# A change to a kernel

A Trainium2 kernel in Tile. Each change is traced through the code before it is run; then its result is given, and at the end why.

## The reference

~~~python
import jax, jax.numpy as jnp
from jax import lax
import numpy as np
D_MODEL = 2048
BATCH = 1
SEQ = 256
DEPTH = 1
FOX_HEADS = 8
FOX_HD = 128
FOX_WIDTH = FOX_HEADS * FOX_HD
Q_BLOCK = 128
MLSTM_HEADS = 4
MLSTM_DQK = 128
MLSTM_DV = 256
MLSTM_QK_WIDTH = MLSTM_HEADS * MLSTM_DQK
MLSTM_V_WIDTH = MLSTM_HEADS * MLSTM_DV
MLSTM_CHUNK = 64
D_FF = 5632
CONV_W = 3
EPS = 1e-6
OFF_FQ = 0
OFF_FK = OFF_FQ + FOX_WIDTH
OFF_FV = OFF_FK + FOX_WIDTH
OFF_FF = OFF_FV + FOX_WIDTH
OFF_MQ = OFF_FF + FOX_HEADS
OFF_MK = OFF_MQ + MLSTM_QK_WIDTH
OFF_MV = OFF_MK + MLSTM_QK_WIDTH
OFF_MO = OFF_MV + MLSTM_V_WIDTH
OFF_MI = OFF_MO + MLSTM_V_WIDTH
OFF_MF = OFF_MI + MLSTM_HEADS
OFF_GA = OFF_MF + MLSTM_HEADS
OFF_GM = OFF_GA + D_MODEL
D_IN = OFF_GM + D_MODEL
kernel_name = "hybrid_fox_mlstm_convffn"
def rmsnorm(x, g):
    x32 = x.astype(jnp.float32)
    y = x32 * lax.rsqrt(jnp.mean(x32 * x32, axis=-1, keepdims=True) + EPS)
    return (y * g.astype(jnp.float32)).astype(x.dtype)
def forgetting_attention(q, k, v, log_f):
    B, S, H, D = q.shape
    F = jnp.cumsum(log_f, axis=1).transpose(0, 2, 1)
    scale = D ** -0.5
    outs = []
    for blk in range(S // Q_BLOCK):
        q0, q1 = blk * Q_BLOCK, (blk + 1) * Q_BLOCK
        qb = q[:, q0:q1].astype(jnp.float32)
        kb = k[:, :q1].astype(jnp.float32)
        vb = v[:, :q1]
        logits = jnp.einsum('bqhd,bkhd->bhqk', qb, kb) * scale
        logits = logits + F[:, :, q0:q1, None] - F[:, :, None, :q1]
        q_pos = q0 + jnp.arange(Q_BLOCK)
        k_pos = jnp.arange(q1)
        causal = k_pos[None, :] <= q_pos[:, None]
        logits = jnp.where(causal, logits, -jnp.inf)
        p = jax.nn.softmax(logits, axis=-1)
        outs.append(jnp.einsum('bhqk,bkhd->bqhd', p.astype(vb.dtype), vb))
    return jnp.concatenate(outs, axis=1)
def mlstm_chunkwise(q, k, v, i_pre, log_f):
    B, S, H, DK = q.shape
    DV = v.shape[-1]
    L = MLSTM_CHUNK
    NC = S // L
    f32 = jnp.float32
    def chunks(a):
        return a.astype(f32).reshape(B, NC, L, H, a.shape[-1]).transpose(1, 0, 3, 2, 4)
    def gchunks(a):
        return a.astype(f32).reshape(B, NC, L, H).transpose(1, 0, 3, 2)
    qc = chunks(q) * (DK ** -0.5)
    kc, vc = chunks(k), chunks(v)
    ic, fc = gchunks(i_pre), gchunks(log_f)
    causal = jnp.tril(jnp.ones((L, L), dtype=bool))
    def step(carry, inp):
        C, n, m = carry
        qt, kt, vt, it, ft = inp
        b = jnp.cumsum(ft, axis=-1)
        dlog = b[..., :, None] - b[..., None, :] + it[..., None, :]
        dlog = jnp.where(causal, dlog, -jnp.inf)
        inter = b + m[..., None]
        m_row = jnp.maximum(inter, dlog.max(axis=-1))
        s = jnp.einsum('bhtd,bhsd->bhts', qt, kt) * jnp.exp(dlog - m_row[..., None])
        inter_w = jnp.exp(inter - m_row)
        num = inter_w[..., None] * jnp.einsum('bhtd,bhde->bhte', qt, C) + jnp.einsum('bhts,bhse->bhte', s, vt)
        den = inter_w * jnp.einsum('bhtd,bhd->bht', qt, n) + s.sum(axis=-1)
        h = num / jnp.maximum(jnp.abs(den), jnp.exp(-m_row))[..., None]
        bL = b[..., -1]
        w_log = bL[..., None] - b + it
        m_new = jnp.maximum(bL + m, w_log.max(axis=-1))
        decay = jnp.exp(bL + m - m_new)
        ws = jnp.exp(w_log - m_new[..., None])
        C_new = decay[..., None, None] * C + jnp.einsum('bhs,bhsd,bhse->bhde', ws, kt, vt)
        n_new = decay[..., None] * n + jnp.einsum('bhs,bhsd->bhd', ws, kt)
        return (C_new, n_new, m_new), h
    init = (jnp.zeros((B, H, DK, DV), f32), jnp.zeros((B, H, DK), f32), jnp.zeros((B, H), f32))
    _, hs = lax.scan(step, init, (qc, kc, vc, ic, fc))
    return hs.transpose(1, 0, 3, 2, 4).reshape(B, S, H, DV).astype(v.dtype)
def causal_dwconv(u, w, b):
    S = u.shape[1]
    up = jnp.pad(u, ((0, 0), (CONV_W - 1, 0), (0, 0)))
    out = b
    for j in range(CONV_W):
        out = out + up[:, j:j + S] * w[j]
    return out
def setup_inputs(seed: int = 0) -> dict:
    key = jax.random.key(seed)
    ks = jax.random.split(key, 20)
    nrm = lambda k, shape, s: jax.random.normal(k, shape, jnp.float32) * s
    L = DEPTH
    return {
        "x": nrm(ks[0], (BATCH, SEQ, D_MODEL), 1.0),
        "norm1_g": 1.0 + nrm(ks[1], (L, D_MODEL), 0.1),
        "w_in": nrm(ks[2], (L, D_MODEL, D_IN), D_MODEL ** -0.5),
        "fox_f_bias": jnp.linspace(1.0, 4.0, FOX_HEADS, dtype=jnp.float32)[None] + nrm(ks[3], (L, FOX_HEADS), 0.1),
        "q_norm_g": 1.0 + nrm(ks[4], (L, FOX_HD), 0.1),
        "k_norm_g": 1.0 + nrm(ks[5], (L, FOX_HD), 0.1),
        "m_i_bias": nrm(ks[6], (L, MLSTM_HEADS), 0.1),
        "m_f_bias": jnp.linspace(3.0, 6.0, MLSTM_HEADS, dtype=jnp.float32)[None] + nrm(ks[7], (L, MLSTM_HEADS), 0.1),
        "m_norm_g": 1.0 + nrm(ks[8], (L, MLSTM_HEADS, MLSTM_DV), 0.1),
        "w_proj_a": nrm(ks[9], (L, FOX_WIDTH, D_MODEL), FOX_WIDTH ** -0.5),
        "w_proj_m": nrm(ks[10], (L, MLSTM_V_WIDTH, D_MODEL), MLSTM_V_WIDTH ** -0.5),
        "w_out": nrm(ks[11], (L, D_MODEL, D_MODEL), D_MODEL ** -0.5),
        "norm2_g": 1.0 + nrm(ks[12], (L, D_MODEL), 0.1),
        "w_up": nrm(ks[13], (L, D_MODEL, 2 * D_FF), D_MODEL ** -0.5),
        "conv_w": nrm(ks[14], (L, CONV_W, 2 * D_FF), CONV_W ** -0.5),
        "conv_b": nrm(ks[15], (L, 2 * D_FF), 0.02),
        "w_down": nrm(ks[16], (L, D_FF, D_MODEL), D_FF ** -0.5),
    }
def reference(x, norm1_g, w_in, fox_f_bias, q_norm_g, k_norm_g, m_i_bias, m_f_bias,
              m_norm_g, w_proj_a, w_proj_m, w_out, norm2_g, w_up, conv_w, conv_b, w_down):
    B, S, _ = x.shape
    for l in range(DEPTH):
        h = rmsnorm(x, norm1_g[l])
        z = jnp.einsum('bsd,de->bse', h, w_in[l])
        fq = rmsnorm(z[..., OFF_FQ:OFF_FK].reshape(B, S, FOX_HEADS, FOX_HD), q_norm_g[l])
        fk = rmsnorm(z[..., OFF_FK:OFF_FV].reshape(B, S, FOX_HEADS, FOX_HD), k_norm_g[l])
        fv = z[..., OFF_FV:OFF_FF].reshape(B, S, FOX_HEADS, FOX_HD)
        f_logf = jax.nn.log_sigmoid((z[..., OFF_FF:OFF_MQ] + fox_f_bias[l]).astype(jnp.float32))
        a_out = forgetting_attention(fq, fk, fv, f_logf).reshape(B, S, FOX_WIDTH)
        mq = z[..., OFF_MQ:OFF_MK].reshape(B, S, MLSTM_HEADS, MLSTM_DQK)
        mk = z[..., OFF_MK:OFF_MV].reshape(B, S, MLSTM_HEADS, MLSTM_DQK)
        mv = z[..., OFF_MV:OFF_MO].reshape(B, S, MLSTM_HEADS, MLSTM_DV)
        m_o = jax.nn.sigmoid(z[..., OFF_MO:OFF_MI]).reshape(B, S, MLSTM_HEADS, MLSTM_DV)
        m_ipre = (z[..., OFF_MI:OFF_MF] + m_i_bias[l]).astype(jnp.float32)
        m_logf = jax.nn.log_sigmoid((z[..., OFF_MF:OFF_GA] + m_f_bias[l]).astype(jnp.float32))
        hm = mlstm_chunkwise(mq, mk, mv, m_ipre, m_logf)
        m_out = (rmsnorm(hm, m_norm_g[l]) * m_o).reshape(B, S, MLSTM_V_WIDTH)
        g_a = jax.nn.sigmoid(z[..., OFF_GA:OFF_GM])
        g_m = jax.nn.sigmoid(z[..., OFF_GM:D_IN])
        merged = (g_a * jnp.einsum('bse,ed->bsd', a_out, w_proj_a[l])
                  + g_m * jnp.einsum('bse,ed->bsd', m_out, w_proj_m[l]))
        x = x + jnp.einsum('bsd,de->bse', merged, w_out[l])
        h2 = rmsnorm(x, norm2_g[l])
        u = causal_dwconv(jnp.einsum('bsd,df->bsf', h2, w_up[l]), conv_w[l], conv_b[l])
        u_gate, u_val = u[..., :D_FF], u[..., D_FF:]
        x = x + jnp.einsum('bsf,fd->bsd', jax.nn.silu(u_gate) * u_val, w_down[l])
    return x
_drawn_inputs = setup_inputs
def setup_inputs(seed=0):
    import zlib
    import numpy as np
    out = dict(_drawn_inputs(seed))
    spreads = {}
    factors = {'q_norm_g': 3.284, 'k_norm_g': 2.945, 'm_i_bias': 200.0, 'conv_b': 4.05}
    for name, (base, spread) in spreads.items():
        noise = np.random.default_rng([zlib.crc32(name.encode()), seed]).standard_normal(out[name].shape)
        drawn = base * np.exp(spread * noise) if base else spread * noise
        out[name] = __import__('jax').numpy.asarray(drawn.astype(out[name].dtype))
    for name, factor in factors.items():
        out[name] = (out[name] * factor).astype(out[name].dtype)
    return out
~~~

## The kernel

This version passes the check below. Parts that the changes do not touch are left out, as marked.

~~~python
from contextlib import ExitStack
import numpy as np
import concourse.bass as bass
import concourse.tile as tile
from concourse import mybir
from concourse._compat import with_exitstack
from concourse.masks import make_causal_mask, make_identity, make_upper_triangular
F32 = mybir.dt.float32
F32R = mybir.dt.float32r
BF16 = mybir.dt.bfloat16
AF = mybir.ActivationFunctionType
ALU = mybir.AluOpType
AX = mybir.AxisListType
P = 128
D = 2048
S = 256
KD = D // P
FH, FD = 8, 128
MH, MDK, MDV = 4, 128, 256
FOXW = FH * FD
MW = MH * MDV
DFF = 5632
NF = DFF // P
EPS = 1e-6
BIG = 1e30
NG = 16
MOG = (348, 346, 346)
# ... lines 28 to 37 stand in the diff
    const = ctx.enter_context(tc.tile_pool(name="const", bufs=1))
    wpool = ctx.enter_context(tc.tile_pool(name="wpool", bufs=3))
    big = ctx.enter_context(tc.tile_pool(name="big", bufs=1))
    work = ctx.enter_context(tc.tile_pool(name="work", bufs=2))
    dram = ctx.enter_context(tc.tile_pool(name="dram", bufs=1, space=bass.MemoryType.DRAM))
    psacc = ctx.enter_context(tc.tile_pool(name="psacc", bufs=4, space=bass.MemoryType.PSUM))
    psaux = ctx.enter_context(tc.tile_pool(name="psaux", bufs=4, space=bass.MemoryType.PSUM))
    def acc_tile(name):
        return psacc.tile([P, 512], F32, tag="acc", name=name)
    def aux_tile(name):
# ... lines 48 to 54 stand in the diff
    def small(name, shape, bufs=4):
        return work.tile(shape, F32, tag=f"s_{name}", bufs=bufs, name=name)
# ... lines 57 to 63 stand in the diff
    for i in range(8):
        add_chunk(a["w_mog0"][i], 2 * (MOG[0] + MOG[1]))
    add_b(a["w_mog1"], MOG[2])
    def add_pairs(ap, patterns):
        for i, kind in enumerate("".join(patterns)):
            pieces = ("b", "b21", "t13", "t24") if kind == "S" else ("whole", "whole")
            add_chunk(ap[i], 2048, pieces)
    for name in ("w_fox", "w_mqk", "w_mv"):
        add_b(a[name], 512)
# ... lines 73 to 88 stand in the diff
        nc.sync.dma_start(raws[i][:, c], src[:, c])
    def split_sub(j):
        if j >= len(subs_of) or j in subs:
            return
        i, s, kind = subs_of[j]
        load_chunk(i)
        if j < KD:
            put(hT[j][:, 0, :], hT[j][:, 1, :], xT[j], cst[:, C_G1 + j : C_G1 + j + 1])
        n = 512 if kind == "b21" else chunks[i][1] // 2
        raw, sums = raws[i], s_tiles.get("sums")
        if kind == "whole":
# ... lines 100 to 108 stand in the diff
                raw[:, :512].unsqueeze(1).to_broadcast([P, 2, 512]),
                src.rearrange("p (i c) -> p i c", i=2), ALU.subtract,
            )
        elif kind == "b21":
            src = raw[:, 1536:]
            nc.vector.tensor_tensor(sums[:, 1024:1536], raw[:, 1024:1536], sums[:, :512], ALU.subtract)
        elif kind == "t13":
            src = sums[:, :1024]
            nc.vector.tensor_tensor(sums[:, 1536:], raw[:, 1536:], sums[:, 1024:1536], ALU.subtract)
        else:
            src = sums[:, 1024:]
        wh = wpool.tile([P, 1024], F32R, tag="wh", bufs=3, name=f"wh{j}")
        wl = wpool.tile([P, 1024], F32R, tag="wl", bufs=3, name=f"wl{j}")
        nc.scalar.activation(wh[:, :n], src, AF.Copy)
        nc.vector.tensor_tensor(wl[:, :n], src, wh[:, :n].bitcast(F32), ALU.subtract)
        subs[j] = (wh[:, :n], wl[:, :n])
    state = {"sub": 0}
    def next_sub(ahead=2):
        j = state["sub"]
        state["sub"] = j + 1
        i = subs_of[j][0]
        for c in range(i, i + 3):
            load_chunk(c)
        for q in range(j, j + ahead):
            split_sub(q)
        return subs.pop(j)
    tasks = []
    def run_tasks(n):
        for _ in range(min(n, len(tasks))):
            tasks.pop(0)()
# ... lines 139 to 145 stand in the diff
                out=lo, in0=src, scalar=scale, in1=hi.bitcast(F32), op0=ALU.mult, op1=ALU.subtract
            )
    def operand(name, n=KD):
        ts = [a8(f"{name}{i}", [4, 2, S], F32R) for i in range((n + 3) // 4)]
        return [ts[k // 4][:, k % 4] for k in range(n)], [
# ... lines 151 to 157 stand in the diff
        sv = scratch("sv", [P, n * P])
        s2, s3, s4 = (sv[:, i * P : (i + 1) * P] for i in range(3))
        s1 = sv[:, 3 * P :] if keep else a21
        nc.vector.tensor_tensor(s3, a21, a11, ALU.subtract)
        nc.vector.tensor_tensor(s1, a21, a22, ALU.add)
        nc.vector.tensor_tensor(s2, s1, a11, ALU.subtract)
        nc.vector.tensor_tensor(s4, a12, s2, ALU.subtract)
        put(dst[0], dst[1], sv)
    def mm(out, lhsT, rhs, start, stop):
        nc.tensor.matmul(out, lhsT, rhs, start=start, stop=stop)
    def product_b(outs, act, k, wh, wl, first, last):
        for tok in range(2):
            t = slice(tok * P, (tok + 1) * P)
            for o, w in zip(outs[tok], wh):
                mm(o, act[k][:, 1, t], w, first, False)
            for o, w in zip(outs[tok], wh):
                mm(o, act[k][:, 0, t], w, False, False)
            for o, w in zip(outs[tok], wl):
                mm(o, act[k][:, 0, t], w, False, last)
    def block_b(name, act, n_k, n, k0=0, per_chunk=1, pool=acc_tile):
        outs = [[pool(f"{name}_{tok}")[:, :n]] for tok in range(2)]
        for k in range(0, n_k, 2):
            wh, wl = next_sub()
            for q in range(2):
                ws = slice(q * n, (q + 1) * n)
# ... lines 183 to 194 left out
    def half_a(z, act, s, tasks_per_sub=1):
        wh, wl = next_sub()
        products_a(z, act, range(8 * s, 8 * s + 8), wh, wl, s == 0, s == 1)
        run_tasks(tasks_per_sub)
    def block_a(name, act, pool=acc_tile):
        z = pool(name)
        for s in range(2):
            half_a(z, act, s)
        return z
    def s_block(name, pairs, s_ops, pattern, pools, dst, add=True, per_piece=0):
        q = [[pools[0](f"{name}q{tok}{h}") for h in range(2)] for tok in range(2)]
        ps, late, left = {}, [], pattern.count("S")
        n_s = left
        def prod(out, x, w, c, first, last):
            wh, wl = w[0][:, c * 512 : (c + 1) * 512], w[1][:, c * 512 : (c + 1) * 512]
            mm(out, x[1], wh, first, False)
            mm(out, x[0], wh, False, False)
            mm(out, x[0], wl, False, last)
        def piece():
            w = next_sub(3)
            for _ in range(min(2, len(late))):
                late.pop(0)()
            run_tasks(per_piece)
            return w
        def tt(o, x, y):
            late.append(lambda: nc.vector.tensor_tensor(o, x, y, ALU.add))
        for m, kind in enumerate(pattern):
            def op(i, tok):
                t = slice(tok * P, (tok + 1) * P)
                return pairs[m][:, i, 0, t], pairs[m][:, i, 1, t]
            if kind == "p":
                last = m == len(pattern) - 1
                ws = [piece(), piece()] if last else []
                todo = (
                    [(i, tok, h) for h in range(2) for tok in range(2) for i in range(2)] if last
                    else [(i, tok, h) for i in range(2) for h in range(2) for tok in range(2)]
                )
                for i, tok, h in todo:
                    if i == len(ws):
                        ws.append(piece())
                    prod(q[tok][h], op(i, tok), ws[i], 1 - h, m == 0 and i == 0, last and i == 1)
# ... lines 236 to 245 stand in the diff
            w = piece()
            prod(ps[5], s1, w, 0, first, last)
            prod(ps[7], s3, w, 1, first, last)
            w = piece()
            prod(ps[6], s2, w, 0, first, last)
            prod(q[1][0], op(1, 1), w, 1, False, False)
            if not last:
                continue
            c11, c12, c21, c22 = (dst(tok, h) for tok in range(2) for h in range(2))
            u2 = scratch("u2", [P, 512])
            if add:
                u3 = scratch("u3", [P, 512])
                late.append(lambda: nc.scalar.activation(u2, ps[1], AF.Copy))
# ... lines 259 to 266 left out
            else:
                late.append(lambda: nc.scalar.activation(c11, ps[1], AF.Copy))
# ... lines 269 to 273 left out
            f()
        return q
    def halves_added(z):
        t = scratch("sum", [P, S], tag="u1k", bufs=5)
        nc.scalar.activation(t, z[:, S:], AF.Copy)
        nc.vector.tensor_tensor(t, t, z[:, :S], ALU.add)
        return t
    cst = const.tile([P, CST], F32, name="cst")
    rows = const.tile([P, NG], F32, name="rows")
# ... lines 283 to 289 stand in the diff
        )
        load_chunk(i, 0)
        load_chunk(i, 1)
    for i in range(4):
        load_first(i)
    warm = scratch("warm", [P, 512]).bitcast(BF16)[:, :512]
    nc.vector.memset(warm, 0.0)
    ps_warm = aux_tile("ps_warm")
    for _ in range(9):
        nc.tensor.matmul(ps_warm, warm[:, :P], warm, start=True, stop=True)
    first = small("first", [P, 1], 1)
    nc.vector.memset(first, 0.0)
    nc.scalar.activation(first, first, AF.Square)
    ident = const.tile([P, P], F32, name="ident")
    make_identity(nc, ident)
    identb = const.tile([P, P], BF16, name="identb")
    make_identity(nc, identb)
    upper = const.tile([P, P], F32, name="upper")
    make_upper_triangular(nc, upper)
    ones = const.tile([P, P], F32, name="ones")
    nc.gpsimd.memset(ones, 1.0)
    mhalf = const.tile([P, 8], F32, name="mhalf")
    nc.gpsimd.memset(mhalf, -0.5)
    mask_qk = const.tile([P, P], BF16, name="mask_qk")
    make_causal_mask(nc, mask_qk, mask_val=-BIG)
    mask_st = const.tile([P, P], BF16, name="mask_st")
# ... lines 316 to 320 left out
    sel = const.tile([3 * 32, FH, P], BF16, name="sel")
# ... lines 322 to 326 left out
        )
    nFT = const.tile([3 * 32, S], BF16, name="nFT")
    MT = const.tile([3 * 32, S], BF16, name="MT")
    nc.gpsimd.memset(MT, 0.0)
    def bf16_parts(parts, rest):
        for i, p in enumerate(parts):
            nc.vector.tensor_copy(p, rest)
            if i < 2:
                nc.vector.tensor_tensor(rest, rest, p, ALU.subtract)
# ... lines 336 to 357 stand in the diff
            nc.vector.tensor_scalar_mul(dg[:, tok * P : (tok + 1) * P], ident, r[:, tok : tok + 1])
        ps = aux_tile("ps_rb")
        mm(ps[:, :S], ones, dg, True, True)
        nc.scalar.activation(rb, ps[:, :S], AF.Copy)
    og = a8("og", [2, MW])
    g16 = const.tile([P, 2, NG], F32, name="g16")
    def gate_evac(z, n, at, c0):
        for tok in range(2):
            r = r1[:, tok : tok + 1]
            if c0:
                nc.vector.scalar_tensor_tensor(
                    out=g16[:, tok, :], in0=z[tok][:, :NG], scalar=r, in1=rows, op0=ALU.mult,
# ... lines 370 to 375 stand in the diff
        for i in range(4, 8) if k == 0 else ():
# ... lines 377 to 386 stand in the diff
    gate_evac(z2, MOG[2], MOG[0] + MOG[1] - NG, 0)
    at4 = const.tile([P, 2, MH], F32, name="at4")
    em = const.tile([P, 2, MH], F32, name="em")
    logf = const.tile([P, 2, 12], F32, name="logf")
    Fs = const.tile([P, 2, 12], F32, name="Fs")
    aT, rowM = small("aT", [MH, S], 1), small("rowM", [MH, S], 1)
    def gates_a():
        x = g16[:, :, :12]
        e, u, l, c = (small(n, [P, 2, 12], 1) for n in ("ge", "gu", "gl", "gc"))
        nc.vector.scalar_tensor_tensor(
            out=c, in0=x, scalar=-1.0, in1=x, op0=ALU.mult, op1=ALU.min
# ... lines 398 to 401 left out
        nc.vector.scalar_tensor_tensor(
            out=c, in0=u, scalar=-1.0, in1=e, op0=ALU.add, op1=ALU.subtract
        )
        nc.vector.reciprocal(u, u)
        nc.vector.tensor_tensor(c, c, u, ALU.mult)
        nc.vector.tensor_tensor(l, l, c, ALU.subtract)
        nc.vector.scalar_tensor_tensor(
            out=logf, in0=x, scalar=0.0, in1=l, op0=ALU.min, op1=ALU.subtract
        )
    def gates_b():
        ps = aux_tile("ps_F")
# ... lines 413 to 425 left out
        for tok in range(2):
# ... lines 427 to 433 left out
        ps = aux_tile("ps_M")
        for tok in range(2):
# ... lines 436 to 442 left out
        nc.scalar.activation(em, m, AF.Exp, scale=-1.0)
# ... lines 444 to 447 left out
    mv = big.tile([P, 2, MH, MDV + 2], F32, tag="mv", name="mv")
    nc.gpsimd.memset(mv[:, :, :, MDV:], 1.0)
    def transpose4(src, name):
        ps = aux_tile(name)
# ... lines 452 to 454 left out
    def qk_evac(z, dst, b, gcol, scale, name):
        for tok in range(2):
            r = r1[:, tok : tok + 1]
            ss, v, c = (small(n, [P, 4]) for n in ("qss", "qv", "qc"))
            for i in range(4):
                junk = junk_tile(P)
                nc.scalar.activation(
                    junk, z[tok][:, i * P : (i + 1) * P], AF.Square, scale=r,
                    accum_out=ss[:, i : i + 1],
                )
            rsqrt_mean(c, ss, FD, v)
            nc.vector.tensor_scalar_mul(c, c, r)
            qn = scratch("qn", [P, 512])
            nc.vector.tensor_tensor(
                qn.rearrange("p (i d) -> p i d", i=4), z[tok].rearrange("p (i d) -> p i d", i=4),
                c.unsqueeze(2).to_broadcast([P, 4, FD]), ALU.mult,
            )
            def finish(tok=tok, qn=qn):
                ps = transpose4(qn, f"ps_{name}{b}{tok}")
                g = cst[:, gcol : gcol + 1]
                out = dst[:, 4 * b : 4 * b + 4, tok * P : (tok + 1) * P]
                nc.vector.tensor_scalar(out, ps, g, scale, ALU.mult, ALU.mult)
            tasks.append(finish)
    for b in range(2):
        qk_evac(block_b(f"fq{b}", hT, KD, 512), qT, b, C_QG, FD**-0.5, "q")
    for b in range(2):
# ... lines 481 to 513 stand in the diff
        for tok in range(2):
            nc.scalar.activation(
                fv[:, tok, b * 512 : (b + 1) * 512], z[tok], AF.Copy, scale=r1[:, tok : tok + 1]
            )
    am, _ = operand("am")
    live = {}
    def fox0(h):
        ps = aux_tile(f"ps_s{h}")
        for q0, n, o in ((0, P, 0), (P, S, P)):
            out = ps[:, o : o + n]
            mm(out, qT[:, h, q0 : q0 + P], kT[:, h, :n], True, False)
            mm(out, sel[:, h, :], nFT[:, :n], False, False)
            mm(ps[:, o + q0 : o + q0 + P], identb, mask_qk, False, True)
        live["s", h] = ps
    def fox1(h):
        ps = live.pop(("s", h))
        p = scratch("p", [P, 512])
        nm, sm = small("nm", [P, 2]), small("sm", [P, 2])
        for i, sl in enumerate((slice(0, P), slice(P, P + S))):
            nc.vector.tensor_reduce(nm[:, i : i + 1], ps[:, sl], AX.X, ALU.max, negate=True)
            nc.scalar.activation(
                p[:, sl], ps[:, sl], AF.Exp, bias=nm[:, i : i + 1], accum_out=sm[:, i : i + 1]
            )
        nc.vector.reciprocal(sm, sm)
# ... lines 538 to 542 left out
        ps = aux_tile(f"ps_t{h}")
# ... lines 544 to 552 left out
        ps = aux_tile(f"ps_o{h}")
# ... lines 554 to 563 left out
    for dst, scale, name in ((mqT, MDK**-0.5, "mq"), (mkT, 1.0, "mk")):
# ... lines 565 to 571 left out
        for tok in range(2):
# ... lines 573 to 577 left out
        ps, pm = aux_tile(f"ps_ks{h}"), aux_tile(f"ps_km{h}")
# ... lines 579 to 584 left out
        ps, pm = live.pop(("ks", h))
# ... lines 586 to 600 left out
    def ml3(h):
        out = live.pop(("n", h))
        dn, ss, v, c = (small(n, [P, 2]) for n in ("dn", "nss", "nv", "nc"))
        mo = scratch("mo", [P, 512])
        for tok in range(2):
# ... lines 606 to 613 left out
        for tok in range(2):
            t = slice(tok, tok + 1)
            junk = junk_tile(MDV)
# ... lines 617 to 621 left out
        for tok in range(2):
# ... lines 623 to 630 left out
        ps = aux_tile(f"ps_mt{h}")
        for tok in range(2):
# ... lines 633 to 641 left out
    tasks.extend([lambda m=m: gate_sums(m) for m in g_sums])
    gates = []
    for b in range(4):
        gt = a8(f"gate{b}", [2, 1024])
        pools = (acc_tile, aux_tile) if b % 2 == 0 else (aux_tile, acc_tile)
        dst = lambda tok, h, gt=gt: gt[:, tok, h * 512 : (h + 1) * 512]
# ... lines 648 to 661 left out
    def merged_pair(m, ms):
        ps = (aux_tile if m < 6 else acc_tile)(f"ps_m{m}")
# ... lines 664 to 673 left out
        nc.scalar.activation(v, ps, AF.Copy)
        t = wo_tile[:, wo_sums.index(m)]
        put_sums(v, (t[:, 0], t[:, 1]), False)
        put_pair(mT_pairs[m], v)
# ... lines 678 to 680 left out
    for b in range(4):
        if b % 2 == 0:
            mg = a8(f"mg{b}", [2, 2, 512])
        ms = [mg[:, b % 2, tok] for tok in range(2)]
        c = slice(b % 2 * 512, (b % 2 + 1) * 512)
        for g in range(2):
            z = block_b(f"p{g}{b}", am, 8, 512, k0=8 * g)
            for tok in range(2):
                gt = gates[2 * g + b // 2][:, tok, c]
                if g == 0:
                    nc.vector.tensor_tensor(ms[tok], z[tok], gt, ALU.mult)
                else:
                    t = scratch("mt", [P, 512])
                    nc.vector.tensor_tensor(t, z[tok], gt, ALU.mult)
                    nc.vector.tensor_tensor(ms[tok], ms[tok], t, ALU.add)
        tasks.extend([lambda m=m, ms=ms: merged_pair(m, ms) for m in (2 * b, 2 * b + 1)])
    x2 = [a8(f"x2{tok}", [D]) for tok in range(2)]
# ... lines 698 to 716 stand in the diff
        if b == 1:
            late_tasks = list(tasks)
            tasks.clear()
        q = s_block(f"wo{b}", mT_pairs, wo_ops, WO_PAIRS, pools, dst, True, 1 - b)
        if b == 1:
            for f in late_tasks:
                f()
        for h in range(2):
# ... lines 725 to 804 stand in the diff
                nc.vector.tensor_tensor(v, v, q[tok][h], ALU.add)
                c = c0 + h * 512
                nc.sync.dma_start(a["out"][tok * P : (tok + 1) * P, c : c + 512], v)
def _blocks(w, n, kt=4):
    k, cols = w.shape
    w = w.reshape(k // (kt * P), kt, P, cols // n, n).transpose(3, 0, 2, 1, 4)
    return np.ascontiguousarray(w).reshape(-1, P, kt * n)
def _pairs(w):
    k, n = w.shape
    w = w.reshape(k // (2 * P), 2, P, n // 1024, 2, 512)[:, :, :, :, ::-1]
    return np.ascontiguousarray(w.transpose(3, 0, 2, 1, 4, 5)).reshape(-1, P, 2048)
def _layout(i):
    w_in = np.asarray(i["w_in"])[0]
    o = np.cumsum([0, FOXW, FOXW, FOXW, FH, MH * MDK, MH * MDK, MW, MW, MH, MH, D, D])
    part = [w_in[:, o[n] : o[n + 1]] for n in range(12)]
    fq, fk, fv, ff, mq, mk, mv, mo, mi, mf, ga, gm = part
    mog = np.concatenate([ff, mf, mi, mo], axis=1)
# ... lines 822 to 833 stand in the diff
    )
    rows = np.concatenate(
        [np.asarray(i[n]).reshape(1, -1) for n in ("fox_f_bias", "m_f_bias", "m_i_bias")],
        axis=1,
    )
    return {
        "x": x,
        "xT": x.reshape(S, KD, P).transpose(2, 1, 0),
        "cst": cst,
        "rows": rows,
        "w_mog0": _blocks(mog[:, : MOG[0] + MOG[1]], MOG[0] + MOG[1], kt=2),
        "w_mog1": _blocks(mog[:, MOG[0] + MOG[1] :], MOG[2]),
        "w_fox": _blocks(np.concatenate([fq, fk, fv], axis=1), 512),
        "w_mqk": _blocks(np.concatenate([mq, mk], axis=1), P, kt=KD),
        "w_mv": _blocks(mv, 512),
# ... lines 849 to 856 stand in the diff
    from concourse.bass_utils import run_bass_kernel_spmd
    nc = bacc.Bacc("TRN2", target_bir_lowering=False, num_devices=1)
    arrays, aps = {}, {}
    for name, v in _layout(inputs).items():
        v = np.ascontiguousarray(v)
        arrays[f"in_{name}"] = v
        aps[name] = nc.dram_tensor(
            f"in_{name}", v.shape, mybir.dt.from_np(v.dtype), kind="ExternalInput"
        ).ap()
    aps["out"] = nc.dram_tensor("out_y", (S, D), F32, kind="ExternalOutput").ap()
# ... lines 867 to 869 left out
    return np.ascontiguousarray(r.results[0]["out_y"]).reshape(1, S, D)
~~~

## The check

Each version is built for the chip and then run in the instruction-level simulator with its race detector on. The run must end, and the outputs must be finite and agree with the reference within bounds. A version can fail by a data race, a semaphore race, a deadlock, NaN or inf, wrong values, a read of memory that it has not written, or a refusal by the build. The simulator fills memory that was never written with NaN and refuses most reads of bytes that still belong to an earlier tile. Tile gives a tile its slot at its first write; tiles of one tag take their slots in the order in which the code first writes them, while other ready work may be reordered; a deadlock over slots is found when the kernel is built.

## Change 1, to the kernel above

~~~diff
--- before.py
+++ after.py
@@ -28,10 +28,20 @@
 PLAIN = "p" * 8
 G_PAIRS = "pSpSpSpp"
 WO_PAIRS = "pSpSpppp"
+UP_PAIRS = "ppSpSppp"
 Y_PAIRS = "ppp" + "Sp" * 7 + "S" + "pppp"
 N_S = Y_PAIRS.count("S")
+N_OUT = 6
+Y_ORDER = list(range(N_OUT, NF // 2)) + list(range(N_OUT))
+Y_KIND = {m: Y_PAIRS[i] for i, m in enumerate(Y_ORDER)}
+W2K = 4
 C_G1, C_G2, C_QG, C_KG, C_MG, C_CONV = 0, 16, 32, 33, 34, 42
 CST = C_CONV + 2 * NF * 4
+class Lazy:
+    def __init__(self, f):
+        self.f = f
+    def __getitem__(self, i):
+        return self.f(i)
 @with_exitstack
 def trunk(ctx: ExitStack, tc: tile.TileContext, a):
     nc = tc.nc
@@ -48,7 +58,7 @@
         return psaux.tile([P, 512], F32, tag="aux", name=name)
     def a8(name, shape, dtype=F32):
         return big.tile([P, *shape], dtype, tag="a8", bufs=15, name=name)
-    def scratch(name, shape, tag="w2k", bufs=4):
+    def scratch(name, shape, tag="w2k", bufs=W2K):
         return work.tile(shape, F32, tag=tag, bufs=bufs, name=name)
     def junk_tile(n):
         return work.tile([P, 512], BF16, tag="junk", bufs=1, name="junk")[:, :n]
@@ -57,7 +67,7 @@
     chunks, subs_of = [], []
     def add_chunk(ap, n, pieces=("whole", "whole")):
         subs_of.extend((len(chunks), i, kind) for i, kind in enumerate(pieces))
-        chunks.append((ap, n, ap.tensor.name))
+        chunks.append((ap, n))
     def add_b(ap, n):
         for i in range(ap.shape[0]):
             add_chunk(ap[i], 4 * n)
@@ -73,16 +83,14 @@
     add_pairs(a["w_g"], [PLAIN] + [G_PAIRS] * 3)
     add_b(a["w_p"], 512)
     add_pairs(a["w_out"], [WO_PAIRS] * 2)
-    n = len(subs_of)
-    add_b(a["w_up"], 512)
-    subs_of[n + 1], subs_of[n + 2] = subs_of[n + 2], subs_of[n + 1]
+    add_pairs(a["w_up"], [UP_PAIRS] * (NF // 4))
     add_pairs(a["w_dn"], [Y_PAIRS] * 2)
-    raws, subs, s_tiles = {}, {}, {"of": None}
+    raws, subs, s_tiles = {}, {}, {}
     n_chunk = len(chunks)
     def load_chunk(i, part=None):
         if i >= n_chunk or (i in raws and part != 1):
             return
-        src, n, _ = chunks[i]
+        src, n = chunks[i]
         if i not in raws:
             raws[i] = wpool.tile([P, 2048], F32, tag="raw", bufs=3, name=f"raw{i}")
         c = slice(0, n) if part is None else slice(part * n // 2, (part + 1) * n // 2)
@@ -100,9 +108,8 @@
             src = raw[:, s * n : (s + 1) * n]
         elif kind == "b":
             src = raw[:, 512:1536]
-            if s_tiles["of"] != chunks[i][2]:
-                s_tiles["of"] = chunks[i][2]
-                s_tiles["sums"] = a8(f"sums{i}", [2048])
+            if not s_tiles:
+                s_tiles["sums"] = a8("sums", [2048])
             sums = s_tiles["sums"]
             nc.vector.tensor_tensor(
                 sums[:, :1024].rearrange("p (i c) -> p i c", i=2),
@@ -139,7 +146,7 @@
     def put(hi, lo, src, scale=None):
         if scale is None:
             nc.scalar.activation(hi, src, AF.Copy)
-            nc.vector.tensor_tensor(lo, src, hi.bitcast(F32), ALU.subtract)
+            return nc.vector.tensor_tensor(lo, src, hi.bitcast(F32), ALU.subtract)
         else:
             nc.scalar.activation(hi, src, AF.Copy, scale=scale)
             nc.vector.scalar_tensor_tensor(
@@ -151,7 +158,7 @@
             ts[m // 2][:, 2 * (m % 2) : 2 * (m % 2) + 2] for m in range(n // 2)
         ]
     def put_pair(pair, src):
-        put(pair[:, :, 0, :], pair[:, :, 1, :], src.rearrange("p (k s) -> p k s", k=2))
+        return put(pair[:, :, 0, :], pair[:, :, 1, :], src.rearrange("p (k s) -> p k s", k=2))
     def put_sums(src, dst, keep):
         a11, a21, a12, a22 = (src[:, i * P : (i + 1) * P] for i in range(4))
         n = 4 if keep else 3
@@ -236,10 +243,10 @@
                 continue
             first, last = left == n_s, left == 1
             left -= 1
+            s1, s2, s3, s4 = s_ops[m]
+            w = piece()
             if first:
                 ps = {i: pools[1](f"{name}p{i}") for i in (1, 5, 7, 6)}
-            s1, s2, s3, s4 = s_ops[m]
-            w = piece()
             prod(ps[1], op(0, 0), w, 0, first, last)
             prod(q[0][1], s4, w, 1, False, False)
             prod(q[0][0], op(1, 0), piece(), 0, False, False)
@@ -283,7 +290,7 @@
     nc.scalar.dma_start(cst[:, :C_CONV], a["cst"][:, :C_CONV])
     xts = [a8(f"xT{i}", [8, S]) for i in range(2)]
     xT = [xts[k // 8][:, k % 8] for k in range(KD)]
-    hT, _ = operand("hT")
+    hT, hT_pairs = operand("hT")
     def load_first(i):
         nc.sync.dma_start(
             xts[i // 4][:, 2 * (i % 4) : 2 * (i % 4) + 2, :], a["xT"][:, 2 * i : 2 * i + 2, :]
@@ -336,22 +343,14 @@
     def rsqrt_mean(out, ss, n, tmp):
         nc.vector.tensor_scalar(tmp, ss, 1.0 / n, EPS, ALU.mult, ALU.add)
         nc.gpsimd.tensor_tensor(out, tmp, mhalf[:, : out.shape[1]], ALU.pow)
-    sq = const.tile([P, S], F32, name="sq")
     rb = const.tile([P, S], F32, name="rb")
     r1, r2 = const.tile([P, 2], F32, name="r1"), const.tile([P, 2], F32, name="r2")
-    def add_square(x, first):
-        if first:
-            nc.scalar.activation(sq, x, AF.Square)
-            return
-        t = scratch("t2", [P, S], tag="u1k", bufs=5)
-        nc.scalar.activation(t, x, AF.Square)
-        nc.gpsimd.tensor_tensor(sq, sq, t, ALU.add)
-    def norm(r):
-        ps = aux_tile("ps_norm")
-        for tok in range(2):
-            mm(ps[:, tok : tok + 1], sq[:, tok * P : (tok + 1) * P], ones[:, :1], True, True)
-        v = small("v", [P, 2], 1)
-        rsqrt_mean(r, ps[:, :2], D, v)
+    def add_squares(ss, x):
+        nc.scalar.activation(junk_tile(512), x, AF.Square, accum_out=ss)
+    def norm(r, ss, n):
+        t, v = small("ss", [P, 2], 1), small("v", [P, 2], 1)
+        nc.vector.tensor_reduce(t, ss, AX.X, ALU.add)
+        rsqrt_mean(r, t, n, v)
     def as_rows(r):
         dg = scratch("dg", [P, S], tag="u1k", bufs=5)
         for tok in range(2):
@@ -370,6 +369,8 @@
                     op1=ALU.add,
                 )
             nc.scalar.activation(og[:, tok, at : at + n - c0], z[tok][:, c0:n], AF.Sigmoid, scale=r)
+    xt = [a8(f"xt{tok}", [D]) for tok in range(2)]
+    ss1 = const.tile([P, 2, 4], F32, name="ss1")
     z = [[acc_tile(f"mog{c}_{tok}")[:, :n] for c, n in enumerate(MOG[:2])] for tok in range(2)]
     for k in range(KD):
         wh, wl = next_sub()
@@ -377,10 +378,15 @@
             load_first(i)
         cols = [slice(0, MOG[0]), slice(MOG[0], MOG[0] + MOG[1])]
         product_b(z, hT, k, [wh[:, c] for c in cols], [wl[:, c] for c in cols], k == 0, k == KD - 1)
-        add_square(xT[k], k == 0)
+        if k == 2:
+            for tok in range(2):
+                nc.gpsimd.dma_start(xt[tok], a["x"][tok * P : (tok + 1) * P, :])
+        if k >= KD // 2:
+            tok, q = divmod(k - KD // 2, 4)
+            add_squares(ss1[:, tok, q : q + 1], xt[tok][:, q * 512 : (q + 1) * 512])
     nc.gpsimd.dma_start(rows, a["rows"].partition_broadcast(P))
     nc.gpsimd.dma_start(cst[:, C_CONV:], a["cst"][:, C_CONV:])
-    tasks.extend([lambda: norm(r1), lambda: as_rows(r1)])
+    tasks.extend([lambda: norm(r1, ss1, D), lambda: as_rows(r1)])
     z2 = block_b("mog2", hT, KD, MOG[2], pool=aux_tile)
     gate_evac([x[0] for x in z], MOG[0], 0, NG)
     gate_evac([x[1] for x in z], MOG[1], MOG[0] - NG, 0)
@@ -481,33 +487,26 @@
         qk_evac(block_b(f"fk{b}", hT, KD, 512), kT, b, C_KG, 1.0, "k")
     _, hN_pairs = operand("hN")
     g_sums = [m for m, kind in enumerate(G_PAIRS) if kind == "S"]
-    g_ops, hv = {}, {}
-    def load_x(m):
-        if m < KD // 2:
-            hv[m] = scratch("hv", [P, 2, S])
-            nc.gpsimd.dma_start(hv[m], a["xT"][:, 2 * m : 2 * m + 2, :])
+    g_ops = {}
+    def whole(pair):
+        v = scratch("gv", [P, 2, S])
+        nc.vector.tensor_tensor(
+            v, pair[:, :, 0, :].bitcast(F32), pair[:, :, 1, :].bitcast(F32), ALU.add
+        )
+        return v
     def normalised(m):
-        load_x(m + 1)
-        v = hv.pop(m)
-        for i in range(2):
-            c = C_G1 + 2 * m + i
-            nc.vector.scalar_tensor_tensor(
-                out=v[:, i, :], in0=v[:, i, :], scalar=cst[:, c : c + 1], in1=rb, op0=ALU.mult,
-                op1=ALU.mult,
-            )
+        v = whole(hT_pairs[m])
+        nc.vector.tensor_tensor(v, v, rb.unsqueeze(1).to_broadcast([P, 2, S]), ALU.mult)
         put_pair(hN_pairs[m], v.rearrange("p k s -> p (k s)"))
     def gate_sums(m):
         i = g_sums.index(m)
         if i % 2 == 0:
             g_ops["tile"] = a8(f"gs{i}", [2, 2, 512], F32R)
-        t, v = g_ops["tile"][:, i % 2], scratch("gv", [P, 2, S])
-        hi, lo = (hN_pairs[m][:, :, l, :].bitcast(F32) for l in range(2))
-        nc.vector.tensor_tensor(v, hi, lo, ALU.add)
+        t, v = g_ops["tile"][:, i % 2], whole(hN_pairs[m])
         put_sums(v.rearrange("p k s -> p (k s)"), (t[:, 0], t[:, 1]), True)
         g_ops[m] = [
             (t[:, 0, c * P : (c + 1) * P], t[:, 1, c * P : (c + 1) * P]) for c in (3, 0, 1, 2)
         ]
-    tasks.append(lambda: load_x(0))
     tasks.extend([lambda m=m: normalised(m) for m in range(KD // 2)])
     for b in range(2):
         z = block_b(f"fv{b}", hT, KD, 512)
@@ -698,19 +697,46 @@
     xs = dram.tile([P, 2, D], F32, name="xs")
     for tok in range(2):
         nc.gpsimd.dma_start(x2[tok], a["x"][tok * P : (tok + 1) * P, :])
-    h2, _ = operand("h2")
+    _, h2_pairs = operand("h2")
     ss2 = const.tile([P, 2, 4], F32, name="ss2")
-    def transposed(k):
-        ps = (aux_tile if k < KD // 2 else acc_tile)(f"ps_h{k}")
+    up_sums = [m for m, kind in enumerate(UP_PAIRS) if kind == "S"]
+    up_tile = big.tile([P, len(up_sums), 2, 3 * P], F32R, tag="mv", name="us")
+    up_ops = {}
+    rs, rho = const.tile([P, 2], F32, name="rs"), const.tile([P, 2], F32, name="rho")
+    xn = {}
+    def scaled(b):
+        xn[b] = a8(f"xn{b}", [2, 1024])
+        for h in range(2):
+            for tok in range(2):
+                c = slice(b * 1024 + h * 512, b * 1024 + (h + 1) * 512)
+                nc.scalar.activation(
+                    xn[b][:, tok, h * 512 : (h + 1) * 512], x2[tok][:, c], AF.Copy,
+                    scale=rs[:, tok : tok + 1],
+                )
+    def transposed(m):
+        b = m // 4
+        ps = (aux_tile if b == 0 else acc_tile)(f"ps_h{m}")
         for i in range(2):
+            c = (2 * m + i) % 8 * P
             for tok in range(2):
                 nc.tensor.transpose(
-                    ps[:, i * S + tok * P : i * S + (tok + 1) * P],
-                    x2[tok][:, (k + i) * P : (k + i + 1) * P], ident,
+                    ps[:, i * S + tok * P : i * S + (tok + 1) * P], xn[b][:, tok, c : c + P], ident
                 )
+        g2 = [cst[:, C_G2 + 2 * m + i : C_G2 + 2 * m + i + 1] for i in range(2)]
+        if m not in up_sums:
+            for i in range(2):
+                put(h2_pairs[m][:, i, 0], h2_pairs[m][:, i, 1], ps[:, i * S : (i + 1) * S], g2[i])
+            return
+        v = scratch("hv", [P, 512])
         for i in range(2):
-            c = C_G2 + k + i
-            put(h2[k + i][:, 0, :], h2[k + i][:, 1, :], ps[:, i * S : (i + 1) * S], cst[:, c : c + 1])
+            t = slice(i * S, (i + 1) * S)
+            nc.scalar.activation(v[:, t], ps[:, t], AF.Copy, scale=g2[i])
+        t = up_tile[:, up_sums.index(m)]
+        put_sums(v, (t[:, 0], t[:, 1]), False)
+        put_pair(h2_pairs[m], v)
+        up_ops[m] = [(h2_pairs[m][:, 0, 0, P:], h2_pairs[m][:, 0, 1, P:])] + [
+            (t[:, 0, c * P : (c + 1) * P], t[:, 1, c * P : (c + 1) * P]) for c in range(3)
+        ]
     for b in range(2):
         pools = (aux_tile, acc_tile) if b == 0 else (acc_tile, aux_tile)
         dst = lambda tok, h, b=b: x2[tok][:, b * 1024 + h * 512 : b * 1024 + (h + 1) * 512]
@@ -725,80 +751,114 @@
             for tok in range(2):
                 v = dst(tok, h)
                 nc.vector.tensor_tensor(v, v, q[tok][h], ALU.add)
-                junk = junk_tile(512)
-                c = 2 * b + h
-                nc.scalar.activation(junk, v, AF.Square, accum_out=ss2[:, tok, c : c + 1])
+                add_squares(ss2[:, tok, 2 * b + h : 2 * b + h + 1], v)
+        if b == 0:
+            norm(rs, ss2[:, :, :2], D // 2)
+        scaled(b)
         for tok in range(2):
             c = slice(b * 1024, (b + 1) * 1024)
             nc.gpsimd.dma_start(xs[:, tok, c], x2[tok][:, c])
-        tasks.extend([lambda k=k: transposed(k) for k in range(8 * b, 8 * b + 8, 2)])
+        tasks.extend([lambda m=m: transposed(m) for m in range(4 * b, 4 * b + 4)])
     def norm2():
-        ss, v = small("ss", [P, 2], 1), small("v", [P, 2], 1)
-        nc.vector.tensor_reduce(ss, ss2, AX.X, ALU.add)
-        rsqrt_mean(r2, ss, D, v)
-    g_tiles, g_pairs = operand("ghl", NF)
+        t = small("rinv", [P, 2], 1)
+        norm(r2, ss2, D)
+        nc.vector.reciprocal(t, rs)
+        nc.vector.tensor_tensor(rho, r2, t, ALU.mult)
     s_dram = dram.tile([P, N_S * 6 * P], F32R, name="s_dram")
-    ubuf = [const.tile([P, S + 2], F32, name=f"u{i}") for i in range(3)]
-    for u in ubuf:
-        nc.gpsimd.memset(u[:, :2], 0.0)
-    def up_evac(f, z):
-        u = ubuf[f % 3]
-        t = halves_added(z)
-        nc.vector.tensor_tensor(u[:, 2:], t, rb, ALU.mult)
-        w = [cst[:, C_CONV + 4 * f + i : C_CONV + 4 * f + i + 1] for i in range(4)]
-        t = scratch("t", [P, S], tag="u1k", bufs=5)
-        nc.scalar.activation(t, u[:, 2:], AF.Identity, scale=w[2], bias=w[3])
-        for i in (1, 0):
-            nc.vector.scalar_tensor_tensor(
-                out=t, in0=u[:, i : i + S], scalar=w[i], in1=t, op0=ALU.mult, op1=ALU.add
-            )
-        return t
-    ups = [aux_tile(f"up{i}") for i in range(2)]
-    half_a(ups[0], h2, 0, 2)
-    tasks.extend([norm2, lambda: as_rows(r2)])
-    half_a(ups[1], h2, 0, 2)
-    half_a(ups[0], h2, 1)
-    half_a(ups[1], h2, 1)
-    n_s = 0
-    for j in range(NF):
+    g_dram = dram.tile([P, N_OUT, 4 * S], F32R, name="g_dram")
+    g_pairs, us, gvs = {}, {}, {}
+    def as_columns(j, c):
+        ps, at = (aux_tile if j // 4 % 2 == 0 else acc_tile)(f"ps_u{j}"), j % 4 * P
+        for h in range(2):
+            for tok in range(2):
+                nc.tensor.transpose(
+                    ps[:, h * S + tok * P : h * S + (tok + 1) * P],
+                    c[:, tok, h * 512 + at : h * 512 + at + P], ident,
+                )
+        us[j] = work.tile([P, 2, S], F32, tag="u2k", bufs=2, name=f"u{j}")
+        nc.scalar.activation(us[j].rearrange("p h s -> p (h s)"), ps, AF.Copy)
+    def convolved(j):
+        u, out = us.pop(j), []
         for i in range(2):
-            z = ups[i] if j == 0 else block_a(f"up{2 * j + i}", h2, aux_tile)
-            t = up_evac(2 * j + i, z)
-            if i == 0:
-                sg = scratch("sg", [P, S], tag="u1k", bufs=5)
-                nc.scalar.activation(sg, t, AF.Silu)
+            f = 2 * j + i
+            w = [cst[:, C_CONV + 4 * f + q : C_CONV + 4 * f + q + 1] for q in range(4)]
+            t = scratch("t", [P, S], tag="u1k", bufs=5)
+            nc.scalar.activation(t, u[:, i, :], AF.Identity, scale=w[2], bias=w[3])
+            for q in (1, 0):
+                d = 2 - q
+                nc.vector.scalar_tensor_tensor(
+                    out=t[:, d:], in0=u[:, i, : S - d], scalar=w[q], in1=t[:, d:], op0=ALU.mult,
+                    op1=ALU.add,
+                )
+            out.append(t)
+        sg = scratch("sg", [P, S], tag="u1k", bufs=5)
+        nc.scalar.activation(sg, out[0], AF.Silu)
+        m = j // 2
         if j % 2 == 0:
-            gv = scratch("gv", [P, 512])
-        nc.vector.tensor_tensor(gv[:, (j % 2) * S : (j % 2 + 1) * S], sg, t, ALU.mult)
+            gvs[m] = scratch("gv", [P, 512])
+        gv = gvs[m]
+        nc.vector.tensor_tensor(gv[:, (j % 2) * S : (j % 2 + 1) * S], sg, out[1], ALU.mult)
         if j % 2 == 0:
-            continue
-        m = j // 2
-        if Y_PAIRS[m] == "S":
-            se = big.tile([P, 2, 3 * P], F32R, tag="mv", name=f"se{m}")
-            put_sums(gv, (se[:, 0], se[:, 1]), False)
+            return
+        if m % 2 == 0:
+            gvs["tile"] = a8(f"ghl{m}", [4, 2, S], F32R)
+        g_pairs[m] = gvs["tile"][:, 2 * (m % 2) : 2 * (m % 2) + 2]
+        if Y_KIND[m] == "S":
+            n = [q for q in Y_ORDER if Y_KIND[q] == "S"].index(m) * 6 * P
+            se = [work.tile([P, 3 * P], F32R, tag="w2k", bufs=W2K, name=f"se{m}_{l}") for l in range(2)]
+            put_sums(gv, se, False)
+            for l in range(2):
+                nc.gpsimd.dma_start(s_dram[:, n + l * 3 * P : n + (l + 1) * 3 * P], se[l])
+        put_pair(g_pairs[m], gv)
+        if m < N_OUT:
             nc.gpsimd.dma_start(
-                s_dram[:, n_s * 6 * P : (n_s + 1) * 6 * P], se.rearrange("p l c -> p (l c)")
-            )
-            n_s += 1
-        put_pair(g_pairs[m], gv)
+                g_dram[:, m], g_pairs[m].rearrange("p k l s -> p (k l s)")
+            )
+    nop = [lambda: None]
+    first_tasks = list(tasks)
+    tasks.clear()
+    tasks.extend(nop * 4 + first_tasks + [norm2])
+    for b in range(NF // 4):
+        pools = (aux_tile, acc_tile) if b % 2 == 0 else (acc_tile, aux_tile)
+        c = a8(f"c{b}", [2, 1024])
+        dst = lambda tok, h, c=c: c[:, tok, h * 512 : (h + 1) * 512]
+        q = s_block(f"up{b}", h2_pairs, up_ops, UP_PAIRS, pools, dst, False, 2)
+        run_tasks(len(tasks))
+        for h in range(2):
+            for tok in range(2):
+                v = dst(tok, h)
+                nc.vector.tensor_tensor(v, v, q[tok][h], ALU.add)
+                nc.scalar.activation(v, v, AF.Copy, scale=rho[:, tok : tok + 1])
+        ts, es = [
+            [lambda j=j, f=f, c=c: f(j, c) if c is not None else f(j) for j in range(4 * b, 4 * b + 4)]
+            for f, c in ((as_columns, c), (convolved, None))
+        ]
+        tasks.extend(nop * 4 + [ts[0]] + nop + [ts[1], es[0], ts[2], ts[3]] + nop + [es[1]])
+        tasks.extend(nop + [es[2]] + nop + [es[3]])
+    for m in range(N_OUT):
+        if m % 2 == 0:
+            t = a8(f"gback{m}", [2, 4 * S], F32R)
+        nc.gpsimd.dma_start(t[:, m % 2], g_dram[:, m])
+        g_pairs[m] = t[:, m % 2].rearrange("p (k l s) -> p k l s", k=2, l=2)
     blocks = []
     for i in range(N_S * 6 // 16):
         t = a8(f"s_ops{i}", [16 * P], F32R)
         nc.gpsimd.dma_start(t, s_dram[:, i * 16 * P : (i + 1) * 16 * P])
         blocks += [t[:, q * P : (q + 1) * P] for q in range(16)]
-    y_ops = {}
-    for i, m in enumerate(m for m, kind in enumerate(Y_PAIRS) if kind == "S"):
-        g = g_pairs[m]
-        y_ops[m] = [(g[:, 0, 0, P:], g[:, 0, 1, P:])] + [
-            (blocks[6 * i + c], blocks[6 * i + 3 + c]) for c in range(3)
+    s_pos = [pos for pos, kind in enumerate(Y_PAIRS) if kind == "S"]
+    def sums_of(pos):
+        g, i = g_pairs[Y_ORDER[pos]], 6 * s_pos.index(pos)
+        return [(g[:, 0, 0, P:], g[:, 0, 1, P:])] + [
+            (blocks[i + c], blocks[i + 3 + c]) for c in range(3)
         ]
+    y_pairs, y_ops = Lazy(lambda pos: g_pairs[Y_ORDER[pos]]), Lazy(sums_of)
     for b in range(2):
         pools = (acc_tile, aux_tile) if b == 0 else (aux_tile, acc_tile)
         xr = big.tile([P, 2, 1024], F32, tag="mv", name=f"xr{b}")
         c0 = b * 1024
         nc.gpsimd.dma_start(xr, xs[:, :, c0 : c0 + 1024])
         dst = lambda tok, h, xr=xr: xr[:, tok, h * 512 : (h + 1) * 512]
-        q = s_block(f"y{b}", g_pairs, y_ops, Y_PAIRS, pools, dst)
+        q = s_block(f"y{b}", y_pairs, y_ops, Y_PAIRS, pools, dst, True, 2)
         for h in range(2):
             for tok in range(2):
                 v = dst(tok, h)
@@ -822,12 +882,12 @@
     x = np.asarray(i["x"])[0]
     kp = lambda v: np.asarray(v).reshape(-1, P).T
     w_up = np.asarray(i["w_up"])[0]
-    halves = lambda w: np.stack(
-        [w[..., :DFF].reshape(*w.shape[:-1], NF, P), w[..., DFF:].reshape(*w.shape[:-1], NF, P)],
-        axis=-2,
-    ).reshape(*w.shape[:-1], 2 * DFF)
+    w_dn = np.asarray(i["w_down"])[0].reshape(NF // 2, 2 * P, D)[Y_ORDER].reshape(DFF, D)
+    def halves(w, n):
+        w = w.reshape(*w.shape[:-1], 2, DFF // n, n).swapaxes(-3, -2)
+        return w.reshape(*w.shape[:-3], 2 * DFF)
     conv = np.concatenate([np.asarray(i["conv_w"])[0], np.asarray(i["conv_b"])], axis=0)
-    conv = halves(conv).reshape(4, 2 * NF, P).transpose(2, 1, 0).reshape(P, -1)
+    conv = halves(conv, P).reshape(4, 2 * NF, P).transpose(2, 1, 0).reshape(P, -1)
     cst = np.concatenate(
         [kp(i["norm1_g"]), kp(i["norm2_g"]), kp(i["q_norm_g"]), kp(i["k_norm_g"]),
          kp(i["m_norm_g"]), conv], axis=1
@@ -849,8 +909,8 @@
         "w_g": _pairs(np.concatenate([ga, gm], axis=1)),
         "w_p": _blocks(np.concatenate([i["w_proj_a"][0], i["w_proj_m"][0]], axis=0), 512),
         "w_out": _pairs(np.asarray(i["w_out"])[0]),
-        "w_up": _blocks(halves(w_up), P, kt=KD),
-        "w_dn": _pairs(np.asarray(i["w_down"])[0]),
+        "w_up": _pairs(halves(w_up, 512)),
+        "w_dn": _pairs(w_dn),
     }
 def kernel(**inputs):
     import concourse.bacc as bacc
~~~

### Trace

**1. The diff, in order.**
- Constants: `UP_PAIRS`, `N_OUT = 6`, `Y_ORDER`, `Y_KIND`, and class `Lazy`.
- `chunks` loses its name field; `sums` becomes one a8 tile for the whole kernel. `w_up` is streamed in the pair format.
- `s_block`: the `ps` dict is made after `piece()`.
- `add_squares`/`norm` replace the squares summed by matmul; new a8 tiles `xt` (2) and const `ss1`.
- `normalised` rebuilds its input from `hT_pairs` instead of loading xT.
- Second norm: `rs` from half the columns, `xn` (2 a8), `up_tile` (tag mv), `rho`.
- Up projection: 11 `s_block`s into a8 tiles `c{b}`, then tasks `as_columns` and `convolved`. Results go to `ghl` tiles, `s_dram` and `g_dram`.
- Reload: `gback` (3 a8), `s_ops` (3 a8). The y blocks use `Lazy` operands and `per_piece` 2.
- Host: `w_dn` rows are permuted by `Y_ORDER`; `w_up` is interleaved in 512-column halves.

**2. First norm.** In the k loop, `divmod(k - 8, 4)` for k = 8..15 gives tok 0 q 0..3, then tok 1 q 0..3. All 8 columns of `ss1` are written before `norm(r1, ss1, D)`, which is queued after the loop. `xt` holds tokens on partitions, so `r1[:, tok]` is the right layout. The accumulator output is fp32 and the bf16 `junk` is only the discarded main output, as in `qk_evac`.

**3. `normalised`.** `whole(hT_pairs[m])` gives hi + lo = x·g1, because `put` scaled by `C_G1`. It is then multiplied by `rb`. The old code multiplied x by g1 and rb, so the value is the same up to rounding of the split.

**4. Is the split rsqrt consistent?** `norm(rs, ss2[:, :, :2], D // 2)` runs after block b = 0, whose columns 2b+h = 0, 1 are written just above it. `xn` = x2·rs, h2 = xn·g2, and c is scaled by `rho` = r2/rs before the convolution. The scale is per token and c has tokens on partitions, so the algebra closes.

**5. Are `up_ops` ready?** `up_sums` = [2, 4]. transposed(0..3) run as `late_tasks` after wo1. transposed(4..7) follow four nops at two tasks per piece, so they run in pieces 3 and 4. Pair 2 (an S) takes pieces 5 to 8 and reads `up_ops[2]`; pair 4 starts at piece 11. Both are written earlier.

**6. PSUM in the up blocks.** up0 has q in aux and ps in acc; transposed(4..7) use acc in pieces 3 and 4. `ps` is first written after piece 5, so these four come first in the tag. For up1, the columns of b = 0 take aux. With tasks [nop×4, ts0, nop, ts1, es0, ts2, ts3, ...], ts0 falls in piece 3, ts1 in piece 4, ts2 and ts3 in piece 5, again before `ps` in aux.

**7. a8 slots at the end.** NF/2 = 22 pairs make 11 ghl tiles; those for m = 0..5 are spilled to `g_dram`. Before y0 the live tiles are sums 1, ghl6..ghl18 7, gback 3, s_ops 3 and c10 1: 15 of 15. `ghl20` is written by convolved(41), which comes after as_columns(43) in the task list, so c10 can be released first. Slots do not cycle here.

**8. Work tag w2k.** `convolved` for an S pair holds gv, sv, se0 and se1: 4 of 4. Tasks finish by piece 8, before `u2` is made at the last S piece (11 or later). No cycle shows.

**9. Which tasks remain after the up loop?** `run_tasks(len(tasks))` stands after `s_block(f"up{b}"...)` but before the `tasks.extend(...)` of the same b. At b = 10 it flushes what is left of b = 9. Then as_columns and convolved for j = 40..43 are queued, and no later line flushes them before the reload loops. They run only through `piece()` inside `s_block(f"y{b}", ..., True, 2)`.

**10. What do those tasks produce?** convolved(41) completes m = 20 and convolved(43) completes m = 21. S positions in `Y_PAIRS` are 3, 5, 7, 9, 11, 13, 15, 17. `Y_ORDER[15]` = 6 + 15 = 21, so `Y_KIND[21]` = "S". The S order is m = 9, 11, 13, 15, 17, 19, 21, 1. For m = 21 the index is 6, so its sums go to `s_dram` columns 36P..42P through `nc.gpsimd.dma_start(s_dram[:, n + l * 3 * P : ...], se[l])`.

**11. When is that region read?** `for i in range(N_S * 6 // 16)` runs i = 0, 1, 2. At i = 2, `nc.gpsimd.dma_start(t, s_dram[:, i * 16 * P : (i + 1) * 16 * P])` reads 32P..48P, which includes 36P..42P. This line stands before the y loop, so it precedes convolved(43) in program order. m = 19 (30P..36P) was written by convolved(39), flushed at b = 10, and m = 1 (42P..48P) in an early block; only m = 21 is absent.

**12. Could dependency tracking reverse it?** The tracker sees a read, then a later write to the same bytes; it holds the write until after the read. It cannot make the read wait for a later-coded write. `Lazy` defers the lookup of `g_pairs`, so m = 20 and 21 are found by positions 14 and 15. But `sums_of` only indexes `blocks`, whose contents were fetched already. No other line writes 36P..42P.

**13. Consequence.** The reload reads 6P columns of DRAM scratch never written. At position 15 of both y blocks, `blocks[36..41]` feed the products with s2, s3 and s4, so the NaN fill would reach PSUM and the output.

**14. Remaining places.** `g_dram` for m < 6 is written in blocks b = 0..2, well before gback reads it. `xr` on tag mv follows `up_tile`, last used in up10.

**15. Weighing.** The reload of `s_dram` for pair 21 before its producer is certain on every schedule. It is met first as a read of unwritten memory; NaN in y would be its later sign. Forecast: the run fails at, or because of, that read.

Verdict before the run: it reads memory that it has not written, or goes out of bounds (chance of passing: 4 in 100).

### Result

The version produced NaN or inf.

~~~text
NonfiniteError: s_dram_5514 has 98304 nan elements, 37.5%
~~~

## Trying a fix

Steps 9 to 11 found it. Of the reloaded 16P columns, 32P..48P, pair 21's missing 6P make 128 x 768 = 98304 elements, 37.5%, as reported for `s_dram_5514`. Only `s_ops2` must follow `convolved(43)`; queueing its reload as the last task preserves the overlap.

~~~diff
--- before.py
+++ after.py
@@ -842,8 +842,11 @@
         g_pairs[m] = t[:, m % 2].rearrange("p (k l s) -> p k l s", k=2, l=2)
     blocks = []
-    for i in range(N_S * 6 // 16):
+    def load_sums(i):
         t = a8(f"s_ops{i}", [16 * P], F32R)
         nc.gpsimd.dma_start(t, s_dram[:, i * 16 * P : (i + 1) * 16 * P])
-        blocks += [t[:, q * P : (q + 1) * P] for q in range(16)]
+        blocks.extend([t[:, q * P : (q + 1) * P] for q in range(16)])
+    for i in range(N_S * 6 // 16 - 1):
+        load_sums(i)
+    tasks.append(lambda: load_sums(N_S * 6 // 16 - 1))
     s_pos = [pos for pos, kind in enumerate(Y_PAIRS) if kind == "S"]
     def sums_of(pos):
~~~

Sixteen tasks remain, so the queued reload runs in piece 9 of y0, after both `se` stores of pair 21. Blocks 32 and up are first looked up at position 13, after 36 pieces. The first two reloads read only finished sums. Slots stay at 15: `ghl20` takes the free one and `s_ops2` the one `c10` leaves. The main risk is a second fault in the y blocks, which the NaN read had hidden. Chance of passing: 88 in 100.

The patched version passed the check.

The pass confirms the order: the third reload now waits for pair 21's stores, and no second fault shows in the y blocks or over slots; the patched version was not run on a chip. The patch cures the fault and keeps the tasks' overlap with y0. It gives up only that reload's place ahead of the y loop. `run_tasks(len(tasks))` ahead of the reloads should also mend it, but would give up that overlap.

## Why change 1 failed

The deciding rule is Tile's: its dependencies follow code order, so a read placed before its writer gets no wait on it. Before the change the stores to `s_dram` stood directly in the up loop, ahead of every reload, which protected these lines. On a chip (not run) the failing version would multiply stale DRAM bytes into y, so the harm is real.

The trace in hindsight. The forecast was right about the cause. The kind of failure in the verdict was wrong: step 15 expected a report of an unwritten read first, with NaN in y as "its later sign", but the check reported NaN in `s_dram` itself. Steps 9 to 11 decided it.

Step 14 is loose: "written in blocks b = 0..2" names where those tasks are queued; they run while `up1` to `up3` are coded. The conclusion there holds. Step 11's "flushed at b = 10" is loose too: at two tasks a piece, `convolved(39)`, the sixteenth task, runs in piece 8 of `up10`, before that flush, which finds nothing left.

Step 13's spread to PSUM and output was not seen, since the check stopped at `s_dram`. A deadlock over slots is found at the build, and both the failing and the patched version were built and run, which settles the slot doubts of steps 6 to 8.

To carry over. When work is deferred through a task list that drains inside later calls, list the tasks still queued at each reload of scratch DRAM and check that every column read was written by code already traced.
